# A change to a kernel

A Trainium2 kernel in Tile. Each change is traced through the code before it is run; then its result is given, and at the end why.

## The inputs

From the reference program:

~~~python
D_MODEL = 1024
BATCH = 1
SEQ = 256
DEPTH = 1
GDN_HEAD_K = 128
GDN_HEAD_V = 128
GDN_HEADS = D_MODEL // GDN_HEAD_V
GDN_CONV = 4
GDN_CHUNK = 64
GDN_QK_DIM = GDN_HEADS * GDN_HEAD_K
GDN_V_DIM = GDN_HEADS * GDN_HEAD_V
GDN_CONV_DIM = 2 * GDN_QK_DIM + GDN_V_DIM
ATT_HEAD_DIM = 128
ATT_HEADS = D_MODEL // ATT_HEAD_DIM
ATT_KV_HEADS = 2
ATT_Q_DIM = ATT_HEADS * ATT_HEAD_DIM
ATT_KV_DIM = ATT_KV_HEADS * ATT_HEAD_DIM
IDX_HEADS = 8
IDX_DIM = 64
TOPK_MAX = 256
Q_BLOCK = 128
ROPE_THETA = 500000.0
ROPE_FRACTION = 4
D_FF = 4 * D_MODEL
EPS = 1e-6
IN_SPLITS = (GDN_CONV_DIM, GDN_V_DIM, GDN_HEADS, GDN_HEADS,
             ATT_Q_DIM, ATT_KV_DIM, ATT_KV_DIM,
             IDX_HEADS * IDX_DIM, IDX_DIM, IDX_HEADS,
             D_MODEL, D_MODEL)
IN_PROJ_DIM = (GDN_CONV_DIM + GDN_V_DIM + 2 * GDN_HEADS + ATT_Q_DIM + 2 * ATT_KV_DIM
               + IDX_HEADS * IDX_DIM + IDX_DIM + IDX_HEADS + 2 * D_MODEL)
CHUNK = 64
HEAD_DIM = 64
N_RET_HEADS = 8
def setup_inputs(seed=0):
    out = dict(first_inputs(seed))
    for name, value in second_inputs(seed + 1).items():
        if name != "x":
            out[name + "_2"] = value
    return out
def setup_inputs(seed=0):
    import zlib
    import numpy as np
    out = dict(_drawn_inputs(seed))
    spreads = {}
    factors = {'gdn_norm_g': 7.23,
     'q_norm_g': 8.0,
     'k_norm_g': 8.0,
     'norm_mlp_g': 2.917,
     'g_mix_2': 4.637,
     'g_ret_out_2': 8.0,
     'g_fox_q_2': 8.0,
     'g_fox_k_2': 8.0,
     'g_xattn_2': 8.0,
     'g_mem_2': 8.0,
     'g_xq_2': 8.0,
     'g_xk_2': 8.0,
     'g_ffn_2': 15.438}
    for name, (base, spread) in spreads.items():
        noise = np.random.default_rng([zlib.crc32(name.encode()), seed]).standard_normal(out[name].shape)
        drawn = base * np.exp(spread * noise) if base else spread * noise
        out[name] = __import__('jax').numpy.asarray(drawn.astype(out[name].dtype))
    for name, factor in factors.items():
        out[name] = (out[name] * factor).astype(out[name].dtype)
    return out
~~~

## The kernel

This version passes the check below. Parts that the changes do not touch are left out, as marked.

~~~python
import math
from contextlib import ExitStack
import numpy as np
import concourse.bass as bass
import concourse.tile as tile
from concourse import mybir
F32 = mybir.dt.float32
F32R = mybir.dt.float32r
BF16 = mybir.dt.bfloat16
I32 = mybir.dt.int32
AF = mybir.ActivationFunctionType
OP = mybir.AluOpType
AX = mybir.AxisListType
PSUM = bass.MemoryType.PSUM
DRAM = bass.MemoryType.DRAM
D = 1024
S = 256
EPS = 1e-6
# ... lines 19 to 56 left out
    def rope(theta, rot):
        inv = np.float32(theta) ** (-np.arange(0, rot, 2, dtype=np.float32) / np.float32(rot))
        ang = (np.arange(S, dtype=np.float32)[:, None] * inv[None, :].astype(np.float32)).astype(np.float32)
        co, si = np.cos(ang), np.sin(ang)
        cc = np.concatenate([co, co], 1).reshape(2, 128, rot).transpose(1, 0, 2)
        ss = np.concatenate([-si, si], 1).reshape(2, 128, rot).transpose(1, 0, 2)
        return cc, ss
    for nm, theta, rot in (("a", 500000.0, 32), ("i", 500000.0, 16)):
        cc, ss = rope(theta, rot)
# ... lines 66 to 68 left out
    s_, t_ = np.arange(128)[:, None], np.arange(256)[None, :]
    ok = t_ // 64 >= s_ // 64
    dec = np.exp(lg[None, :, None] * np.abs(t_ - s_)[:, None, :]) * ok[:, None, :] * 64.0 ** -0.5
    cc, ss = rope(10000.0, 64)
    rot = np.concatenate([cc.reshape(128, 128), ss.reshape(128, 128)], 1).astype(np.float32)
    return c, dec.astype(np.float32).reshape(128, 2048), rot
class Kern:
    def __init__(self, tc, aps, dbg=None):
        self.tc, self.nc, self.a, self.dbg = tc, tc.nc, aps, dbg or {}
        self.V, self.S, self.G, self.T = tc.nc.vector, tc.nc.scalar, tc.nc.gpsimd, tc.nc.tensor
    def dump(self, name, ap):
        if name in self.dbg:
            self.nc.sync.dma_start(self.dbg[name], ap)
    def ps(self, shape, tag="ms"):
        return self.psum.tile(shape, F32, name=tag, tag=tag, bufs=BANKS[tag])
    def sm_tile(self, shape, name, bufs=2):
        return self.small.tile(shape, F32, name=name, tag=name, bufs=bufs)
    def rsqrt(self, v, shape, name):
        V = self.V
        y = self.sm_tile(shape, "rs_" + name)
        t = self.sm_tile(shape, "rt_" + name)
        V.tensor_scalar(y.bitcast(I32), v.bitcast(I32), -0.5, 1597463007.0, op0=OP.mult, op1=OP.add)
        for _ in range(3):
            V.tensor_tensor(t, y, y, op=OP.mult)
            V.scalar_tensor_tensor(t, t, -0.5, v, op0=OP.mult, op1=OP.mult)
            V.scalar_tensor_tensor(y, t, 1.5, y, op0=OP.add, op1=OP.mult)
        return y
    def mean_rsqrt(self, ss, n, shape, name, eps=EPS):
        v = self.sm_tile(shape, "rv_" + name)
        self.V.tensor_scalar(v, ss, 1.0 / n, eps, op0=OP.mult, op1=OP.add)
        return self.rsqrt(v, shape, name)
    def log1p(self, u, shape, name):
        V = self.V
# ... lines 102 to 104 left out
        V.tensor_scalar(s2, u, 2.0, None, op0=OP.add)
        V.reciprocal(s2, s2)
        V.tensor_tensor(s, u, s2, op=OP.mult)
        V.tensor_tensor(s2, s, s, op=OP.mult)
        V.tensor_scalar(q, s2, 1.0 / 17.0, None, op0=OP.mult)
        for k in range(7, 0, -1):
            V.scalar_tensor_tensor(q, q, 1.0 / (2 * k + 1), s2, op0=OP.add, op1=OP.mult)
# ... lines 112 to 134 stand in the diff
                    self.mm(pt[t][:, :n], xh[:, k0 + k, ts], h[:, k], k0 + k == 0, False)
                    self.mm(pt[t][:, :n], xl[:, k0 + k, ts], h[:, k], False, False)
            for t in range(2):
                ts = slice(t * 128, t * 128 + 128)
                for k in range(4):
                    self.mm(pt[t][:, :n], xh[:, k0 + k, ts], l[:, k], False, k0 + k == nk - 1)
        for t in range(2):
            evac(t, pt[t][:, :n])
    def dense_ch(self, xT, w, c0, n, evac, tag=("mm", "mm"), halves=False):
        xh, xl = xT
        pc = [self.piece(w[k0 * 128:(k0 + 4) * 128, c0:c0 + n], 4, n) for k0 in (0, 4)]
        if halves:
            pts = [self.ps([128, 2, 256], tag[j // 256]) for j in range(0, n, 256)]
            for i, (h, l) in enumerate(pc):
                for j, pt in enumerate(pts):
                    for m in range(2):
                        cs = slice(j * 256 + m * 128, j * 256 + m * 128 + 128)
# ... lines 152 to 171 left out
    def xT_tiles(self, where=None):
        pool, th, tl = where or (self.act, "hTh", "hTl")
        return (pool.tile([128, 8, 256], F32R, name="xTh", tag=th), pool.tile([128, 8, 256], F32R, name="xTl", tag=tl))
    def transposed(self, src, gcol=None, xT=None, half=None):
        xh, xl = xT = xT or self.xT_tiles()
# ... lines 177 to 192 left out
    def sumsq(self, src, name):
        ss = self.sm_tile([128, 2], "ss_" + name)
        for t in range(2):
            junk = self.tmp.tile([128, 1024], BF16, name="junk", tag=self.jtag, bufs=2 if self.jtag == "pT" else 1)
            self.S.activation(junk, src[:, t], AF.Square, accum_out=ss[:, t:t + 1])
        return ss
    def rope(self, x, cc, ss, nh, half, tag):
        G = self.G
        w = 2 * half
        t1 = self.tmp.tile([128, nh, w], F32, name="rp1", tag=self.rtag or "rp1", bufs=self.nw if self.rtag else 1)
        t2 = self.tmp.tile([128, nh, w], F32, name="rp2", tag=self.rtag or "rp2", bufs=self.nw if self.rtag else 1)
        def b(a):
            return a[:, None, :].to_broadcast([128, nh, a.shape[1]])
        G.tensor_tensor(t2[:, :, :half], x[:, :, half:w], b(ss[:, :half]), op=OP.mult)
        G.tensor_tensor(t2[:, :, half:], x[:, :, :half], b(ss[:, half:w]), op=OP.mult)
        G.tensor_tensor(t1, x[:, :, :w], b(cc), op=OP.mult)
        G.tensor_tensor(x[:, :, :w], t1, t2, op=OP.add)
    @staticmethod
    def bcast(v):
        return bass.AP(tensor=v.tensor, offset=v.offset, ap=[[0, 128], [1, v.shape[0]]])
    def load_x(self, eng):
        x = self.res.tile([128, 2, 1024], F32, name="x", tag="res")
        for t in range(2):
            eng.dma_start(x[:, t], self.a["x"][0, t * 128:t * 128 + 128, :])
        return x
    def mixer1(self, xin):
# ... lines 219 to 229 stand in the diff
        v88 = lambda x: x.rearrange("p a b -> p (a b)")[:, :704].rearrange("p (k n) -> p k n", k=8)
        wk = w.rearrange("(k p) n -> p k n", p=128)
        self.nc.sync.dma_start(v88(raw)[:, :, :16], wk[:, :, 4096:4112])
# ... lines 233 to 246 stand in the diff
        V.tensor_copy(nar, pq[:, :, :88])
        V.tensor_scalar(nar[:, :, 80:88], nar[:, :, 80:88], 8.0 ** -0.5 * 64.0 ** -0.5, None, op0=OP.mult)
        sh = [128, 2, 8]
        b8 = lambda ap: ap[:, None, :].to_broadcast(sh)
        xa = self.sm_tile(sh, "xa")
# ... lines 252 to 257 left out
        S.activation(na, self.r1["a_log"], AF.Exp)
        V.tensor_scalar(na, na, -1.0, None, op0=OP.mult)
        lp = self.log1p(ex[:, :, :8], sh, "g")
        gt = self.sm_tile(sh, "gt")
        V.scalar_tensor_tensor(gt, xa, 0.0, lp, op0=OP.max, op1=OP.add)
        V.tensor_tensor(gt, gt, b8(na), op=OP.mult)
# ... lines 264 to 270 stand in the diff
        V.tensor_copy(gc, pg)
        eg = self.sm_tile([128, 8], "eg")
        S.activation(eg, gc[:, 1], AF.Exp)
        neg = self.sm_tile([128, 8], "neg")
# ... lines 275 to 292 stand in the diff
        cw = self.p["conv_w"]
        ssk = self.sm_tile([128, 2, 8], "ssk")
        ssq = self.sm_tile([128, 2, 8], "ssq")
        st = {}
        def conv(ct, u, ys):
# ... lines 298 to 320 left out
        def chunk(base, which):
            def evac(j, pt):
                for m in range(2):
# ... lines 324 to 328 left out
                    else:
# ... lines 330 to 334 left out
                        for t in range(2):
                            T.transpose(p[:, t, m], y[:, t * 128:t * 128 + 128], self.ident)
                        if m == 1:
                            for t in range(2):
                                o = nv[:, t * 8 + h - 1:t * 8 + h + 1]
                                V.tensor_tensor(o, p[:, t], nk[:, t, h - 1:h + 1, None].to_broadcast([128, 2, 128]),
# ... lines 341 to 413 stand in the diff
                for j in range(4):
                    T.matmul(p[:, j], BT[:, 4 * g + j], TT[:, 4 * g + j], start=True, stop=True)
                V.tensor_tensor(PM[:, 4 * g:4 * g + 4], p, mask[:, None, :].to_broadcast([128, 4, 128]), op=OP.mult)
            for g in range(4):
                sl = slice(4 * g, 4 * g + 4)
                pt_ = self.ps([128, 4, 128], "lv")
                for u in range(4 * g, 4 * g + 4):
                    T.matmul(pt_[:, u - 4 * g], X[:, u], PM[:, u], start=True, stop=True)
                px = self.ps([128, 4, 128], "lv")
                for u in range(4 * g, 4 * g + 4):
                    T.matmul(px[:, u - 4 * g], PM[:, u], X[:, u], start=True, stop=True)
                V.tensor_tensor(TT[:, sl], TT[:, sl], pt_, op=OP.add)
                V.tensor_tensor(X[:, sl], X[:, sl], px, op=OP.add)
        def last(t):
            p = self.ps([128, 8, 64], "lv")
            for h in range(8):
                u = 8 * t + h
                T.matmul(p[64:, h], BT[:64, u, 64:], TT[:64, u, :64], start=True, stop=True)
            pm = PM[:, 8 * t:8 * t + 8, :64]
            V.tensor_copy(pm[64:], p[64:])
            p2 = self.ps([128, 8, 64], "lv")
            for h in range(8):
# ... lines 436 to 457 stand in the diff
                u = 8 * t + 4 * g + j
                T.matmul(p[:, j], X[:, u], nv[:, u], start=True, stop=True)
            V.tensor_tensor(out[:, 4 * g:4 * g + 4], p,
                            cj[:, t, 4 * g:4 * g + 4, None].to_broadcast([128, 4, 128]), op=OP.mult)
        def o_norm(t, g, o):
            hs = slice(4 * g, 4 * g + 4)
            junk = tmp.tile([128, 128], BF16, name="jk", tag="jk1", bufs=1)
            for j in range(4):
                S.activation(junk, o[:, j], AF.Square, accum_out=so[:, t, 4 * g + j:4 * g + j + 1])
            v = self.sm_tile([128, 4], "ov")
            V.tensor_tensor(v, cq[:, t, hs], cq[:, t, hs], op=OP.mult)
            V.tensor_tensor(v, v, so[:, t, hs], op=OP.mult)
# ... lines 470 to 484 stand in the diff
                                dec[:, 4 * g:4 * g + 4, None].to_broadcast([128, 4, 128]), op=OP.mult)
                p = self.ps([128, 4, 128], "lv")
                for j in range(4):
                    h = 4 * g + j
                    T.matmul(p[:, j], ktok[:, h], yd[:, h], start=True, stop=True)
                S.copy(S1[:, 4 * g:4 * g + 4], p)
            for g in range(2):
                p = self.ps([128, 4, 128], "lv")
# ... lines 493 to 503 left out
                p = self.ps([128, 4, 128], "lv")
# ... lines 505 to 508 left out
            for g in range(2):
                hs = slice(4 * g, 4 * g + 4)
                for t in range(2):
                    p = self.ps([128, 4, 128], "lv")
                    for j in range(4):
                        h = 4 * g + j
                        T.matmul(p[:, j], PT[:, 8 * t + h], (y0, y1)[t][:, h], start=True, stop=True)
                    if t:
                        V.tensor_tensor(oo[:, 1, hs], PM[:, hs], p, op=OP.add)
                    else:
                        S.copy(oo[:, 0, hs], p)
# ... lines 520 to 549 stand in the diff
                hs = [(b % 2) + 2 * (per * (b // 2) + j) for j in range(per)]
                p = self.ps([128, per, nk_])
                for j, h in enumerate(hs):
                    o = 64 * (h % 2)
                    T.matmul(p[:, j], iqT[o:o + 64, h // 2, t * 128:t * 128 + 128], iqT[o:o + 64, 4, :nk_],
# ... lines 555 to 568 left out
        av = b1.tile([128, 2, 256], F32, name="av")
        qT = b1.tile([128, 10, 256], F32, name="qT")
        def qk_evac(t, p, h0, n, gname):
            q = tmp.tile([128, 4, 128], F32, name="aq", tag="pre", bufs=2)
            S.copy(q[:, :n].rearrange("p h d -> p (h d)"), p)
            ss = self.sm_tile([128, 4], "aqs")
            junk = tmp.tile([128, 128], BF16, name="jk", tag="jk2", bufs=1)
            for j in range(n):
                S.activation(junk, q[:, j], AF.Square, accum_out=ss[:, j:j + 1])
            rr = self.mean_rsqrt(ss[:, :n], 128, [128, n], f"aq{n}")
            for j in range(n):
                V.scalar_tensor_tensor(q[:, j], q[:, j], rr[:, j:j + 1], self.r1[gname], op0=OP.mult, op1=OP.mult)
            self.rope(q[:, :n], c["acc"].rearrange("p (t r) -> p t r", t=2)[:, t],
                      c["ass"].rearrange("p (t r) -> p t r", t=2)[:, t], n, 16, f"a{n}")
# ... lines 583 to 602 stand in the diff
            js = slice(b * per, b * per + per)
            for j in range(per):
                V.tensor_tensor_reduce(e[:, j], p[:, j], am[t], 1.0, -3e38, op0=OP.add, op1=OP.max,
                                       accum_out=mx[:, b * per + j:b * per + j + 1])
            V.tensor_scalar(mx[:, js], mx[:, js], -sc_, None, op0=OP.mult)
# ... lines 608 to 619 stand in the diff
            V.tensor_copy(pT, pp)
            po = self.ps([128, per, 128])
            for j in range(per):
                kv = (4 * hg + b * per + j) // 4
                for s2 in range(t + 1):
                    T.matmul(po[:, j], pT[:, j * (t + 1) + s2], av[:, s2, kv * 128:kv * 128 + 128], start=s2 == 0,
# ... lines 626 to 673 stand in the diff
    def add_proj(self, xT, w, x, then):
        xh, xl = xT
        acc = [[self.ps([128, 512], g) for g in gs] for gs in (("mm", "mm"), ("mm", "lv"))]
        for i in range(2):
            for ch in range(2):
                sl = slice(ch * 512, ch * 512 + 512)
                h, l = self.piece(w[i * 512:i * 512 + 512, sl], 4, 512)
                for t in range(2):
                    ts = slice(t * 128, t * 128 + 128)
# ... lines 683 to 685 left out
                for t in range(2):
                    ts = slice(t * 128, t * 128 + 128)
# ... lines 688 to 694 left out
        V, S, G, a = self.V, self.S, self.G, self.a
# ... lines 696 to 698 left out
        acc = [[self.ps([128, 512], g) for g in gs] for gs in (("mm", "mm"), ("mm", "lv"))]
# ... lines 700 to 728 left out
        V = self.V
# ... lines 730 to 734 left out
        V.tensor_tensor(self.rm2, self.rm, self.rm, op=OP.mult)
        return self.transposed(mem, self.p["g_mem_2"], self.xT_tiles((self.xm, "mTh", "mTl")))
    def down(self, hid, w, r0, nk, acc, first, last, then=None):
        hh, hl = hid
        for ch in range(2):
# ... lines 740 to 754 left out
    def mixer2(self, x, hT, memT):
        V, S, G, T = self.V, self.S, self.G, self.T
        b2, tmp, c, a = self.b2, self.tmp, self.c, self.a
# ... lines 758 to 760 left out
        V.tensor_tensor(r2, r, r, op=OP.mult)
        dect = b2.tile([128, 8, 256], F32, name="dect", tag="dect")
        self.nc.gpsimd.dma_start(dect.rearrange("p h t -> p (h t)"), a["dec"])
        raw = self.wraw.tile([128, 4, 512], F32, name="raw", tag="raw")
        whi = self.whi.tile([128, 4, 512], F32R, name="whi", tag="whi")
# ... lines 766 to 770 left out
        pn = self.ps([128, 512], "mm")
# ... lines 772 to 777 left out
        pq = self.ps([128, 2, 8])
        for t in range(2):
            T.transpose(pq[:, t], fT[:8, t * 128:t * 128 + 128], self.ident[:8, :8])
        sh = [128, 2, 8]
# ... lines 782 to 788 left out
        V.scalar_tensor_tensor(lf, fx, 0.0, lf, op0=OP.min, op1=OP.subtract)
# ... lines 790 to 802 left out
            def f(t, p):
                q = tmp.tile([128, 8, 64], F32, name="rq", tag="w", bufs=self.nw)
                S.activation(q.rearrange("p h d -> p (h d)"), p, AF.Copy, scale=r[:, t:t + 1])
                self.rope(q, rot[:, 0, t], rot[:, 1, t], 8, 32, "r")
                pa = self.ps([128, 4, 128])
                qf = q.rearrange("p h d -> p (h d)")
                for j in range(4):
                    T.transpose(pa[:, j], qf[:, j * 128:j * 128 + 128], self.ident)
                S.copy(rT[nm][:, :, t * 128:t * 128 + 128], pa)
# ... lines 812 to 828 left out
                p = self.ps([128, 2, 256], "lv")
                p1 = self.ps([128, 2, 128], "lv")
# ... lines 831 to 868 left out
            fT_[nm] = b2.tile([128, 8, 256], F32, name=nm + "T", tag=nm + "T")
# ... lines 870 to 901 left out
                    p = self.ps([128, 2, nk_], "lv")
# ... lines 903 to 940 left out
                q = tmp.tile([128, 2, 256], F32, name="xh", tag="w", bufs=self.nw)
# ... lines 942 to 969 left out
        for ch in range(2):
            self.dense_tok(memT, a["w_xkv_2"], ch * 512, 512, xh_evac(xkT, ch, rm, rm2, "g_xk_2"))
        xT = self.xT_tiles()
# ... lines 973 to 976 left out
        V.tensor_tensor(rx2, rx, rx, op=OP.mult)
        xqT = b2.tile([128, 8, 256], F32, name="xqT", tag="fqT")
        for ch in range(2):
            self.dense_tok(xT, a["w_xq_2"], ch * 512, 512, xh_evac(xqT, ch, rx, rx2, "g_xq_2"))
        for ch in range(2):
# ... lines 982 to 1012 left out
        hT = self.xT_tiles()
# ... lines 1014 to 1016 left out
    def ffn2(self, x, hT):
        V, S, a, c = self.V, self.S, self.a, self.c
        r = self.mean_rsqrt(self.sumsq(x, "x"), D, [128, 2], "x")
        dg = self.tmp.tile([128, 2, 128], F32, name="dgr", tag="dgr", bufs=1)
# ... lines 1021 to 1027 left out
        acc = [[self.ps([128, 512], g) for g in gs] for gs in (("mm", "mm"), ("mm", "lv"))]
# ... lines 1029 to 1045 left out
        def then(ch):
            sl = slice(ch * 512, ch * 512 + 512)
# ... lines 1048 to 1052 left out
        for i, (c0, n) in enumerate(cuts):
# ... lines 1054 to 1056 left out
    def run(self):
        tc, nc, a = self.tc, self.nc, self.a
        with ExitStack() as ctx:
            E = ctx.enter_context
            self.consts = E(tc.tile_pool(name="consts", bufs=1))
            self.small = E(tc.tile_pool(name="small", bufs=2))
            self.psum = E(tc.tile_pool(name="psum", bufs=4, space=PSUM))
            self.dram = E(tc.tile_pool(name="dram", bufs=1, space=DRAM))
            self.wraw = E(tc.tile_pool(name="wraw", bufs=4))
            self.whi = E(tc.tile_pool(name="whi", bufs=2))
            self.wlo = E(tc.tile_pool(name="wlo", bufs=2))
            self.act = E(tc.tile_pool(name="act", bufs=1))
            self.res = E(tc.tile_pool(name="res", bufs=1))
            cst = self.consts.tile([128, CONST_N], F32, name="cst")
            par = self.consts.tile([128, PARAM_N], F32, name="par")
            self.c = {k: cst[:, lo:hi] for k, (lo, hi) in CONST.items()}
            self.p = {k: par[:, lo:hi] for k, (lo, hi) in PARAM.items()}
            self.ident = self.c["ident"]
# ... lines 1075 to 1086 stand in the diff
                self.xm = c23.enter_context(tc.tile_pool(name="xm", bufs=1))
                with ExitStack() as c2:
                    self.tmp = c2.enter_context(tc.tile_pool(name="tmp2", bufs=2))
                    self.jtag = "junk"
                    self.dump("x1", x)
                    hT, memT = self.mlp1(x, hT)
                    self.dump("x2", x)
                with ExitStack() as c3:
                    self.b2 = c3.enter_context(tc.tile_pool(name="b2", bufs=1))
                    self.tmp = c3.enter_context(tc.tile_pool(name="tmp3", bufs=2))
                    row = self.b2.tile([128, ROW2_N], F32, name="row2")
# ... lines 1098 to 1100 left out
                    hT = self.mixer2(x, hT, memT)
            with ExitStack() as c4:
                self.tmp = c4.enter_context(tc.tile_pool(name="tmp4", bufs=2))
# ... lines 1104 to 1111 left out
    par = []
# ... lines 1113 to 1138 left out
~~~

## The check

Each version is built for the chip and then run in the instruction-level simulator with its race detector on. The run must end, and the outputs must be finite and agree with the reference within bounds. A version can fail by a data race, a semaphore race, a deadlock, NaN or inf, wrong values, a read of memory that it has not written, or a refusal by the build. The simulator fills memory that was never written with NaN and refuses most reads of bytes that still belong to an earlier tile. Tile gives a tile its slot at its first write; tiles of one tag take their slots in the order in which the code first writes them, while other ready work may be reordered; a deadlock over slots is found when the kernel is built.

## Change 1, to the kernel above

~~~diff
--- before.py
+++ after.py
@@ -112,23 +112,26 @@
         V.scalar_tensor_tensor(q, q, 1.0, s, op0=OP.add, op1=OP.mult)
         V.tensor_scalar(q, q, 2.0, None, op0=OP.mult)
         return q
-    def piece(self, src, nk, ncols):
+    def piece(self, src, nk, ncols, parts=1):
         raw = self.wraw.tile([128, 4, 512], F32, name="raw", tag="raw")
         hi = self.whi.tile([128, 4, 512], F32R, name="whi", tag="whi")
         lo = self.wlo.tile([128, 4, 512], F32R, name="wlo", tag="wlo")
         r = raw[:, :nk, :ncols]
         h, l = hi[:, :nk, :ncols], lo[:, :nk, :ncols]
-        self.nc.sync.dma_start(r, src.rearrange("(k p) n -> p k n", p=128))
-        self.S.copy(h, r)
-        self.V.tensor_sub(l, r, h.bitcast(F32))
+        v = src.rearrange("(k p) n -> p k n", p=128)
+        for i in range(parts):
+            k = slice(i * nk // parts, (i + 1) * nk // parts)
+            self.nc.sync.dma_start(r[:, k], v[:, k])
+            self.S.copy(h[:, k], r[:, k])
+            self.V.tensor_sub(l[:, k], r[:, k], h[:, k].bitcast(F32))
         return h, l
     def mm(self, out, l, r, start, stop):
         self.T.matmul(out, l, r, start=start, stop=stop, skip_group_check=True)
-    def dense_tok(self, xT, w, c0, n, evac, nk=8):
+    def dense_tok(self, xT, w, c0, n, evac, nk=8, parts=1):
         xh, xl = xT
         pt = [self.ps([128, 512], "mm") for _ in range(2)]
         for k0 in range(0, nk, 4):
-            h, l = self.piece(w[k0 * 128:(k0 + 4) * 128, c0:c0 + n], 4, n)
+            h, l = self.piece(w[k0 * 128:(k0 + 4) * 128, c0:c0 + n], 4, n, parts)
             for t in range(2):
                 ts = slice(t * 128, t * 128 + 128)
                 for k in range(4):
@@ -219,11 +222,32 @@
         V, S, G, T = self.V, self.S, self.G, self.T
         b1, tmp, c, w = self.b1, self.tmp, self.c, self.a["w_in"]
         tri = c["tri"]
-        cs = lambda n: c[n][:, None, :].to_broadcast([128, 4, 128])
-        r = self.mean_rsqrt(self.sumsq(xin, "x"), D, [128, 2], "x")
-        for t in range(2):
-            V.tensor_scalar(xin[:, t], xin[:, t], r[:, t:t + 1], None, op0=OP.mult)
-        hT = self.transposed(xin, self.p["norm_mix_g"])
+        xh, xl = hT = self.xT_tiles()
+        g = self.p["norm_mix_g"]
+        for t in range(2):
+            ts = slice(t * 128, t * 128 + 128)
+            ss = self.sm_tile([128, 1], "ssx")
+            junk = tmp.tile([128, 1024], BF16, name="junk", tag=self.jtag, bufs=2)
+            S.activation(junk, xin[:, t], AF.Square, accum_out=ss)
+            r = self.mean_rsqrt(ss, D, [128, 1], f"x{t}")
+            V.tensor_scalar(xin[:, t], xin[:, t], r, None, op0=OP.mult)
+            for b in range(2):
+                p = self.ps([128, 4, 128])
+                for k in range(4):
+                    T.transpose(p[:, k], xin[:, t, (4 * b + k) * 128:(4 * b + k + 1) * 128], self.ident)
+                for k in range(4):
+                    kt = 4 * b + k
+                    S.activation(xh[:, kt, ts], p[:, k], AF.Copy, scale=g[:, kt:kt + 1])
+                    V.scalar_tensor_tensor(xl[:, kt, ts], p[:, k], g[:, kt:kt + 1], xh[:, kt, ts].bitcast(F32),
+                                           op0=OP.mult, op1=OP.subtract)
+        iqT = b1.tile([128, 5, 256], F32, name="iqT")
+        iqs = []
+        def idx_evac(t, p):
+            iq = tmp.tile([128, 10, 64], F32, name="iq", tag="pre", bufs=2)
+            S.copy(iq[:, :8].rearrange("p h d -> p (h d)"), p)
+            iqs.append(iq)
+        self.dense_tok(hT, w, 5648, 512, idx_evac, parts=2)
+        self.rest()
         raw = self.wraw.tile([128, 4, 512], F32, name="raw", tag="raw")
         whi = self.whi.tile([128, 4, 512], F32R, name="whi", tag="whi")
         wlo = self.wlo.tile([128, 4, 512], F32R, name="wlo", tag="wlo")
@@ -233,14 +257,14 @@
         self.nc.sync.dma_start(v88(raw)[:, :, 16:], wk[:, :, 6160:6232])
         S.copy(v88(whi), v88(raw))
         V.tensor_sub(v88(wlo), v88(raw), v88(whi).bitcast(F32))
-        pn = self.ps([128, 512], "mm")
+        pn = self.ps([128, 512], "lv")
         for k in range(8):
             self.mm(pn[:88, :256], v88(whi)[:, k], hT[0][:, k], k == 0, False)
             self.mm(pn[:88, :256], v88(whi)[:, k], hT[1][:, k], False, False)
             self.mm(pn[:88, :256], v88(wlo)[:, k], hT[0][:, k], False, k == 7)
         nT = tmp.tile([128, 256], F32, name="nT", tag="cacc")
         S.copy(nT[:88], pn[:88, :256])
-        pq = self.ps([128, 2, 128])
+        pq = self.ps([128, 2, 128], "lv")
         for t in range(2):
             T.transpose(pq[:, t, :88], nT[:88, t * 128:t * 128 + 128], self.ident[:88, :88])
         nar = b1.tile([128, 2, 88], F32, name="nar")
@@ -264,7 +288,7 @@
         beta = self.sm_tile(sh, "beta")
         V.tensor_scalar(beta, ex[:, :, 8:], 1.0, None, op0=OP.add)
         V.reciprocal(beta, beta)
-        pg = self.ps([128, 2, 8])
+        pg = self.ps([128, 2, 8], "lv")
         for t in range(2):
             T.matmul(pg[:, t], tri, gt[:, t], start=True, stop=True)
         gc = self.sm_tile(sh, "gc")
@@ -275,18 +299,33 @@
         V.tensor_scalar(neg, eg, -1.0, None, op0=OP.mult)
         W = b1.tile([128, 16, 128], F32, name="W", tag="WX")
         for q in range(4):
-            pb = self.ps([128, 4, 128])
+            pb = self.ps([128, 4, 128], "lv")
             for j in range(4):
-                u = 4 * q + j
-                t, h = divmod(u, 8)
-                T.matmul(pb[:, j], gt[:, t, h:h + 1].to_broadcast([128, 128]), tri, start=True, stop=True)
+                t, h = divmod(4 * q + j, 8)
+                T.transpose(pb[:, j], gc[:, t, h:h + 1].to_broadcast([128, 128]), self.ident)
             for j in range(4):
-                u = 4 * q + j
-                t, h = divmod(u, 8)
-                V.scalar_tensor_tensor(W[:, u], pb[:, j], gc[:, t, h:h + 1], c["cmT"], op0=OP.subtract, op1=OP.min)
+                t, h = divmod(4 * q + j, 8)
+                V.scalar_tensor_tensor(W[:, 4 * q + j], pb[:, j], gc[:, t, h:h + 1], c["cmT"], op0=OP.subtract,
+                                       op1=OP.min)
             S.activation(W[:, 4 * q:4 * q + 4], W[:, 4 * q:4 * q + 4], AF.Exp)
         dec = self.sm_tile([128, 8], "dec")
         V.tensor_copy(dec, W[:, 0:8, 127])
+        def idx_rest(t):
+            iq = iqs[t]
+            V.tensor_copy(iq[:, 8], nar[:, t, 16:80])
+            self.rope(iq[:, :9], c["icc"].rearrange("p (t r) -> p t r", t=2)[:, t],
+                      c["iss"].rearrange("p (t r) -> p t r", t=2)[:, t], 9, 8, "i")
+            G.tensor_copy(iq[:, 9], iq[:, 8])
+            iqf = iq.rearrange("p h d -> p (h d)")
+            pa = self.ps([128, 4, 128])
+            pb = self.ps([128, 128])
+            for j in range(5):
+                o = pa[:, j] if j < 4 else pb
+                T.transpose(o, iqf[:, j * 128:j * 128 + 128], self.ident)
+            S.copy(iqT[:, :4, t * 128:t * 128 + 128], pa)
+            V.tensor_copy(iqT[:, 4, t * 128:t * 128 + 128], pb)
+        for t in range(2):
+            idx_rest(t)
         yt = [b1.tile([128, 8, 2, 128], F32, name=f"yqk{t}", tag=("zg", "yqk1")[t]) for t in range(2)]
         ktok = b1.tile([128, 8, 128], F32, name="ktok")
         nv = b1.tile([128, 16, 128], F32, name="nv", tag="nv")
@@ -341,73 +380,72 @@
                                                 op=OP.mult)
                             st[2] = None
             return evac
-        for ch in (2, 3):
-            self.dense_ch(hT, w, ch * 512, 512, chunk(ch * 4, 0))
-        vk = self.sm_tile(sh, "vk")
-        V.tensor_scalar(vk, ssk, EPS, None, op0=OP.add)
-        rk = self.rsqrt(vk, sh, "k")
-        nk = self.sm_tile(sh, "nk")
-        V.tensor_tensor(nk, vk, rk, op=OP.mult)
-        cj = self.sm_tile(sh, "cj")
-        V.tensor_tensor(cj, rk, rk, op=OP.mult)
-        V.tensor_tensor(cj, cj, beta, op=OP.mult)
-        cn = self.sm_tile(sh, "cn")
-        V.tensor_scalar(cn, cj, -1.0, None, op0=OP.mult)
-        for ch in (0, 1):
-            self.dense_ch(hT, w, ch * 512, 512, chunk(ch * 4, 1))
+        def k_factors():
+            vk = self.sm_tile(sh, "vk")
+            V.tensor_scalar(vk, ssk, EPS, None, op0=OP.add)
+            rk = self.rsqrt(vk, sh, "k")
+            nk = self.sm_tile(sh, "nk")
+            V.tensor_tensor(nk, vk, rk, op=OP.mult)
+            cj = self.sm_tile(sh, "cj")
+            V.tensor_tensor(cj, rk, rk, op=OP.mult)
+            V.tensor_tensor(cj, cj, beta, op=OP.mult)
+            cn = self.sm_tile(sh, "cn")
+            V.tensor_scalar(cn, cj, -1.0, None, op0=OP.mult)
+            return nk, cj, cn
         BT = b1.tile([128, 16, 128], F32, name="BT", tag="BT")
         PT = b1.tile([128, 16, 128], F32, name="PT")
-        for t in range(2):
-            for hp in range(4):
-                p = self.ps([128, 2, 2, 128])
-                for m in range(2):
-                    h = 2 * hp + m
-                    T.matmul(p[:, m], yt[t][:, h, 0], yt[t][:, h], start=True, stop=True)
-                for m in range(2):
-                    u = t * 8 + 2 * hp + m
-                    V.scalar_tensor_tensor(BT[:, u], p[:, m, 0], cn[:, t, 2 * hp + m:2 * hp + m + 1], W[:, u],
-                                           op0=OP.mult, op1=OP.mult)
-                u = t * 8 + 2 * hp
-                V.tensor_tensor(PT[:, u:u + 2], p[:, :, 1], W[:, u:u + 2], op=OP.mult)
+        def products(t, dst, which):
+            for g in range(2):
+                p = self.ps([128, 4, 128], "lv")
+                for m in range(4):
+                    h = 4 * g + m
+                    T.matmul(p[:, m], yt[t][:, h, 0], yt[t][:, h, which], start=True, stop=True)
+                u = t * 8 + 4 * g
+                if which == 0:
+                    for m in range(4):
+                        V.scalar_tensor_tensor(dst[:, u + m], p[:, m], cn[:, t, 4 * g + m:4 * g + m + 1], W[:, u + m],
+                                               op0=OP.mult, op1=OP.mult)
+                else:
+                    V.tensor_tensor(dst[:, u:u + 4], p, W[:, u:u + 4], op=OP.mult)
         bd = c["bd"]
-        dg = tmp.tile([128, 16, 16], F32, name="dg", tag="dg", bufs=1)
-        V.tensor_scalar(dg, BT[:, :, 0:16], bd[:, 0:1], None, op0=OP.mult)
-        for b in range(1, 8):
-            V.scalar_tensor_tensor(dg, BT[:, :, 16 * b:16 * b + 16], bd[:, b:b + 1], dg, op0=OP.mult, op1=OP.add)
-        d1 = self.dram.tile([16, 128, 16], F32, name="d1")
-        d2 = self.dram.tile([2, 16, 128, 16], F32, name="d2")
-        self.nc.gpsimd.dma_start(d1.rearrange("u p i -> p u i"), dg)
-        L = tmp.tile([128, 16, 16], F32, name="L", tag="sco")
-        self.nc.gpsimd.dma_start(L.rearrange("q j i -> q (j i)"),
-                                 d1.rearrange("u p i -> (u p i)").rearrange("(q e) -> q e", q=128))
-        TB = tmp.tile([128, 2, 16, 16], F32, name="TB", tag="tb", bufs=1)
-        sc = tmp.tile([128, 16, 16], F32, name="scr", tag="dg", bufs=1)
-        T0 = TB[:, 0]
-        V.memset(T0.rearrange("q i c -> q (i c)"), 0.0)
-        V.memset(T0.rearrange("q i c -> q (i c)")[:, ::17], 1.0)
-        for i in range(1, 16):
-            V.tensor_tensor(sc[:, :i, :i], T0[:, :i, :i].rearrange("q j c -> q c j"),
-                            L[:, :i, i][:, None, :].to_broadcast([128, i, i]), op=OP.mult)
-            V.tensor_reduce(T0[:, i, :i], sc[:, :i, :i], axis=AX.X, op=OP.add)
-        V.tensor_copy(TB[:, 1], T0.rearrange("q i c -> q c i"))
-        self.nc.gpsimd.dma_start(d2.rearrange("m u p i -> m (u p i)").rearrange("m (q e) -> q m e", q=128),
-                                 TB.rearrange("q m i c -> q m (i c)"))
-        cb = tmp.tile([128, 2, 16, 16], F32, name="cb", tag="tb", bufs=1)
-        for m in range(2):
-            self.nc.gpsimd.dma_start(cb[:, m], d2[m].rearrange("u p i -> p u i"))
-        for ch in (4, 5):
-            self.dense_ch(hT, w, ch * 512, 512, chunk(ch * 4, 2))
-        self.dump("nv", nv)
-        TT = b1.tile([128, 16, 128], F32, name="TT", tag="TT")
-        X = b1.tile([128, 16, 128], F32, name="X", tag="WX")
-        bdb = bd[:, None, :, None].to_broadcast([128, 8, 8, 16])
-        for t in range(2):
-            us = slice(8 * t, 8 * t + 8)
-            V.tensor_tensor(X[:, us].rearrange("p u (b i) -> p u b i", b=8),
-                            cb[:, 1, us][:, :, None, :].to_broadcast([128, 8, 8, 16]), bdb, op=OP.mult)
-            G.tensor_tensor(TT[:, us].rearrange("p u (b i) -> p u b i", b=8),
-                            cb[:, 0, us][:, :, None, :].to_broadcast([128, 8, 8, 16]), bdb, op=OP.mult)
-        PM = b1.tile([128, 16, 128], F32, name="PM", tag="zg")
+        def blocks():
+            dg = tmp.tile([128, 16, 16], F32, name="dg", tag="dg", bufs=1)
+            V.tensor_scalar(dg, BT[:, :, 0:16], bd[:, 0:1], None, op0=OP.mult)
+            for b in range(1, 8):
+                V.scalar_tensor_tensor(dg, BT[:, :, 16 * b:16 * b + 16], bd[:, b:b + 1], dg, op0=OP.mult, op1=OP.add)
+            d1 = self.dram.tile([16, 128, 16], F32, name="d1")
+            d2 = self.dram.tile([2, 16, 128, 16], F32, name="d2")
+            G.dma_start(d1.rearrange("u p i -> p u i"), dg)
+            L = tmp.tile([128, 16, 16], F32, name="L", tag="L", bufs=1)
+            G.dma_start(L.rearrange("q j i -> q (j i)"),
+                        d1.rearrange("u p i -> (u p i)").rearrange("(q e) -> q e", q=128))
+            TB = tmp.tile([128, 2, 16, 16], F32, name="TB", tag="tb", bufs=1)
+            sc = tmp.tile([128, 16, 16], F32, name="scr", tag="dg", bufs=1)
+            T0 = TB[:, 0]
+            V.memset(T0.rearrange("q i c -> q (i c)"), 0.0)
+            V.memset(T0.rearrange("q i c -> q (i c)")[:, ::17], 1.0)
+            for i in range(1, 16):
+                V.tensor_tensor(sc[:, :i, :i], T0[:, :i, :i].rearrange("q j c -> q c j"),
+                                L[:, :i, i][:, None, :].to_broadcast([128, i, i]), op=OP.mult)
+                V.tensor_reduce(T0[:, i, :i], sc[:, :i, :i], axis=AX.X, op=OP.add)
+            V.tensor_copy(TB[:, 1], T0.rearrange("q i c -> q c i"))
+            G.dma_start(d2.rearrange("m u p i -> m (u p i)").rearrange("m (q e) -> q m e", q=128),
+                        TB.rearrange("q m i c -> q m (i c)"))
+            cb = tmp.tile([128, 2, 16, 16], F32, name="cb", tag="tb", bufs=1)
+            for m in range(2):
+                G.dma_start(cb[:, m], d2[m].rearrange("u p i -> p u i"))
+            return cb
+        def expand(cb):
+            TT = b1.tile([128, 16, 128], F32, name="TT", tag="TT")
+            X = b1.tile([128, 16, 128], F32, name="X", tag="WX")
+            bdb = bd[:, None, :, None].to_broadcast([128, 8, 8, 16])
+            for t in range(2):
+                us = slice(8 * t, 8 * t + 8)
+                V.tensor_tensor(X[:, us].rearrange("p u (b i) -> p u b i", b=8),
+                                cb[:, 1, us][:, :, None, :].to_broadcast([128, 8, 8, 16]), bdb, op=OP.mult)
+                G.tensor_tensor(TT[:, us].rearrange("p u (b i) -> p u b i", b=8),
+                                cb[:, 0, us][:, :, None, :].to_broadcast([128, 8, 8, 16]), bdb, op=OP.mult)
+            return TT, X
         def level(mask):
             for g in range(4):
                 p = self.ps([128, 4, 128], "lv")
@@ -436,22 +474,14 @@
                 u = 8 * t + h
                 T.matmul(p2[:64, h], pm[64:, h], X[64:, u, 64:], start=True, stop=True)
             S.copy(X[:64, 8 * t:8 * t + 8, 64:], p2[:64])
-        level(c["e32"])
-        level(c["e64"])
-        for t in range(2):
-            last(t)
-        self.dump("X", X)
-        yy = b1.tile([128, 16, 128], F32, name="yy", tag="TT")
-        ys = b1.tile([128, 16, 128], F32, name="ys", tag="BT")
-        y0, y1, yd, S1 = yy[:, :8], yy[:, 8:], ys[:, :8], ys[:, 8:]
-        cq = self.sm_tile(sh, "cq")
-        V.tensor_scalar(cq, ssq, EPS, None, op0=OP.add)
-        cq = self.rsqrt(cq, sh, "q")
-        V.tensor_scalar(cq, cq, 128.0 ** -0.5, None, op0=OP.mult)
         so = self.sm_tile(sh, "so")
         of = self.sm_tile(sh, "of")
-        gb = self.res.tile([128, 2, 1024], F32, name="gb", tag="res")
-        oo = b1.tile([128, 2, 8, 128], F32, name="oo", tag="nv")
+        def q_factors():
+            cq = self.sm_tile(sh, "cq")
+            V.tensor_scalar(cq, ssq, EPS, None, op0=OP.add)
+            cq = self.rsqrt(cq, sh, "q")
+            V.tensor_scalar(cq, cq, 128.0 ** -0.5, None, op0=OP.mult)
+            return cq
         def solve(t, g, out):
             p = self.ps([128, 4, 128], "lv")
             for j in range(4):
@@ -470,15 +500,11 @@
             V.tensor_scalar(v, v, 1.0 / 128, EPS, op0=OP.mult, op1=OP.add)
             f = self.rsqrt(v, [128, 4], "o")
             V.tensor_tensor(of[:, t, hs], f, cq[:, t, hs], op=OP.mult)
-        def merge(g, zg):
-            sl = slice(g * 512, g * 512 + 512)
-            for t in range(2):
-                for j in range(4):
-                    h = 4 * g + j
-                    z = zg[:, t, h * 128:(h + 1) * 128]
-                    V.scalar_tensor_tensor(z, oo[:, t, h], of[:, t, h:h + 1], z, op0=OP.mult, op1=OP.mult)
-                V.tensor_tensor(zg[:, t, sl], zg[:, t, sl], gb[:, t, sl], op=OP.add)
         def gdn():
+            yy = b1.tile([128, 16, 128], F32, name="yy", tag="TT")
+            ys = b1.tile([128, 16, 128], F32, name="ys", tag="BT")
+            y0, y1, yd, S1 = yy[:, :8], yy[:, 8:], ys[:, :8], ys[:, 8:]
+            oo = b1.tile([128, 2, 8, 128], F32, name="oo", tag="nv")
             for g in range(2):
                 solve(0, g, y0)
                 V.tensor_tensor(yd[:, 4 * g:4 * g + 4], y0[:, 4 * g:4 * g + 4],
@@ -520,30 +546,13 @@
             for g in range(2):
                 for t in range(2):
                     o_norm(t, g, oo[:, t, 4 * g:4 * g + 4])
-        gdn()
-        zg = b1.tile([128, 2, 1024], F32, name="zg", tag="zg")
-        iqT = b1.tile([128, 5, 256], F32, name="iqT")
-        def idx_evac(t, p):
-            iq = tmp.tile([128, 10, 64], F32, name="iq", tag="pre", bufs=2)
-            S.copy(iq[:, :8].rearrange("p h d -> p (h d)"), p)
-            V.tensor_copy(iq[:, 8], nar[:, t, 16:80])
-            self.rope(iq[:, :9], c["icc"].rearrange("p (t r) -> p t r", t=2)[:, t],
-                      c["iss"].rearrange("p (t r) -> p t r", t=2)[:, t], 9, 8, "i")
-            G.tensor_copy(iq[:, 9], iq[:, 8])
-            iqf = iq.rearrange("p h d -> p (h d)")
-            pa = self.ps([128, 4, 128])
-            pb = self.ps([128, 128])
-            for j in range(5):
-                o = pa[:, j] if j < 4 else pb
-                T.transpose(o, iqf[:, j * 128:j * 128 + 128], self.ident)
-            S.copy(iqT[:, :4, t * 128:t * 128 + 128], pa)
-            V.tensor_copy(iqT[:, 4, t * 128:t * 128 + 128], pb)
+            return oo
         am = {}
         def index(t):
             nk_ = 128 * (t + 1)
             per = 512 // nk_
             cm = c["cm2"][:, 256 - nk_:]
-            sco = tmp.tile([128, 256], F32, name="sco", tag="sco")
+            sco = tmp.tile([128, 256], F32, name="sco", tag="sco", bufs=1)
             s_ = sco[:, :nk_]
             V.tensor_copy(s_, cm)
             for b in range(8 // per):
@@ -583,20 +592,22 @@
             pa = self.ps([128, 4, 128])
             for j in range(n):
                 T.transpose(pa[:, j], q[:, j], self.ident)
-            V.tensor_copy(qT[:, h0:h0 + n, t * 128:t * 128 + 128], pa[:, :n])
+            S.copy(qT[:, h0:h0 + n, t * 128:t * 128 + 128], pa[:, :n])
         def kv_evac(t, p):
-            V.tensor_copy(av[:, t], p[:, 256:])
+            S.copy(av[:, t], p[:, 256:])
             qk_evac(t, p[:, :256], 8, 2, "k_norm_g")
+        def aq(ch):
+            self.dense_tok(hT, w, 4112 + 512 * ch, 512, lambda t, p: qk_evac(t, p, 4 * ch, 4, "q_norm_g"))
         sc_ = 128.0 ** -0.5
-        att = {}
+        sa = {}
         def scores(t, hg, b):
             nk_ = 128 * (t + 1)
             per = 512 // nk_
             if b == 0:
-                att[t, hg] = self.sm_tile([128, 4], "amx"), self.sm_tile([128, 4], "asm")
-            mx, sm = att[t, hg]
-            p = self.ps([128, per, nk_], "lv")
-            e = att[t, hg, b] = tmp.tile([128, per, nk_], F32, name="ae", tag="ae", bufs=2)
+                sa[t, hg] = self.sm_tile([128, 4], "amx"), self.sm_tile([128, 4], "asm")
+            mx, sm = sa[t, hg]
+            p = self.ps([128, per, nk_])
+            e = sa[t, hg, b] = tmp.tile([128, per, nk_], F32, name="ae", tag="ae", bufs=2)
             for j in range(per):
                 h = 4 * hg + b * per + j
                 T.matmul(p[:, j], qT[:, h, t * 128:t * 128 + 128], qT[:, 8 + h // 4, :nk_], start=True, stop=True)
@@ -608,12 +619,12 @@
             for j in range(per):
                 i = b * per + j
                 S.activation(e[:, j], e[:, j], AF.Exp, bias=mx[:, i:i + 1], scale=sc_, accum_out=sm[:, i:i + 1])
-        def values(t, hg, b):
+        def values(t, hg, b, att):
             nk_ = 128 * (t + 1)
             per = 512 // nk_
-            mx, sm = att[t, hg]
-            e = att[t, hg, b]
-            pp = self.ps([128, 4, 128], "lv")
+            mx, sm = sa[t, hg]
+            e = sa[t, hg, b]
+            pp = self.ps([128, 4, 128])
             for i in range(4):
                 T.transpose(pp[:, i], e.rearrange("p a b -> p (a b)")[:, i * 128:i * 128 + 128], self.ident)
             pT = tmp.tile([128, 4, 128], F32, name="pT", tag="pT", bufs=2)
@@ -626,48 +637,89 @@
                              stop=s2 == t, skip_group_check=True)
             js = slice(b * per, b * per + per)
             V.reciprocal(sm[:, js], sm[:, js])
-            for j in range(per):
-                i = b * per + j
-                h = 4 * hg + i
-                gs = gb[:, t, h * 128:h * 128 + 128]
-                V.scalar_tensor_tensor(gs, po[:, j], sm[:, i:i + 1], gs, op0=OP.mult, op1=OP.mult)
+            h = 4 * hg + b * per
+            V.tensor_tensor(att[:, t, h * 128:(h + per) * 128].rearrange("p (h d) -> p h d", h=per), po,
+                            sm[:, js, None].to_broadcast([128, per, 128]), op=OP.mult)
+        def dk(ch):
+            self.dense_ch(hT, w, ch * 512, 512, chunk(ch * 4, (1, 0, 2)[ch // 2]))
+        self.dense_tok(hT, w, 5136, 512, kv_evac)
+        dk(2)
+        dk(3)
+        nk, cj, cn = k_factors()
+        for t in range(2):
+            products(t, BT, 0)
+        cb = blocks()
+        aq(0)
+        for t in range(2):
+            index(t)
+        dk(0)
+        aq(1)
+        dk(1)
+        for t in range(2):
+            products(t, PT, 1)
+        cq = q_factors()
+        TT, X = expand(cb)
+        PM = b1.tile([128, 16, 128], F32, name="PM", tag="zg")
+        level(c["e32"])
+        dk(4)
+        dk(5)
+        self.dump("nv", nv)
+        level(c["e64"])
+        for t in range(2):
+            last(t)
+        self.dump("X", X)
+        ga = self.res.tile([128, 2, 1024], F32, name="ga", tag="res")
+        att = self.res.tile([128, 2, 1024], F32, name="att", tag="res")
+        def ga_evac(ch):
+            return lambda t, p: S.copy(ga[:, t, ch * 512:ch * 512 + 512], p)
+        def gb_evac(ch):
+            def f(t, p):
+                s_ = tmp.tile([128, 512], F32, name="sgb", tag="ae", bufs=2)
+                S.activation(s_, p, AF.Sigmoid)
+                a_ = att[:, t, ch * 512:ch * 512 + 512]
+                G.tensor_tensor(a_, a_, s_, op=OP.mult)
+            return f
+        steps = [(t, hg, b) for hg in range(2) for t in range(2) for b in range(t + 1)]
+        def attend(ks):
+            for k in ks:
+                if k == 0:
+                    scores(*steps[0])
+                if k + 1 < len(steps):
+                    scores(*steps[k + 1])
+                values(*steps[k], att)
+        attend(range(3))
+        oo = gdn()
+        attend(range(3, 6))
+        for ch in range(2):
+            self.dense_tok(hT, w, 6232 + 512 * ch, 512, ga_evac(ch))
+        for ch in range(2):
+            self.dense_tok(hT, w, 7256 + 512 * ch, 512, gb_evac(ch))
+        og = b1.tile([128, 2, 1024], F32, name="og", tag="yqk1")
+        for ch in range(2):
+            for t in range(2):
+                gs = ga[:, t, ch * 512:ch * 512 + 512]
+                S.activation(gs, gs, AF.Sigmoid)
+                gs = gs.rearrange("p (h d) -> p h d", h=4)
+                G.tensor_tensor(gs, gs, self.r1["gdn_norm_g"][:, None, :].to_broadcast([128, 4, 128]), op=OP.mult)
+                for j in range(4):
+                    h = 4 * ch + j
+                    V.scalar_tensor_tensor(og[:, t, h * 128:h * 128 + 128], oo[:, t, h], of[:, t, h:h + 1], gs[:, j],
+                                           op0=OP.mult, op1=OP.mult)
+        mg = b1.tile([128, 2, 1024], F32, name="mg", tag="zg")
         def z_evac(ch):
             def f(t, p):
-                S.activation(zg[:, t, ch * 512:ch * 512 + 512], p, AF.Silu)
-                z = zg[:, t, ch * 512:ch * 512 + 512].rearrange("p (h d) -> p h d", h=4)
-                G.tensor_tensor(z, z, self.r1["gdn_norm_g"][:, None, :].to_broadcast([128, 4, 128]), op=OP.mult)
+                sl = slice(ch * 512, ch * 512 + 512)
+                s_ = tmp.tile([128, 512], F32, name="sz", tag="ae", bufs=2)
+                S.activation(s_, p, AF.Silu)
+                V.tensor_tensor(s_, s_, og[:, t, sl], op=OP.mult)
+                V.tensor_tensor(mg[:, t, sl], s_, att[:, t, sl], op=OP.add)
             return f
-        def ga_evac(ch):
-            def f(t, p):
-                s_ = tmp.tile([128, 512], F32, name="sga", tag="ae", bufs=2)
-                S.activation(s_, p, AF.Sigmoid)
-                z = zg[:, t, ch * 512:ch * 512 + 512]
-                G.tensor_tensor(z, z, s_, op=OP.mult)
-            return f
-        def gb_evac(ch):
-            return lambda t, p: S.activation(gb[:, t, ch * 512:ch * 512 + 512], p, AF.Sigmoid)
-        self.dense_tok(hT, w, 5648, 512, idx_evac)
-        for t in range(2):
-            index(t)
-        self.dense_tok(hT, w, 5136, 512, kv_evac)
-        for ch in range(2):
-            self.dense_tok(hT, w, 4112 + 512 * ch, 512, lambda t, p, ch=ch: qk_evac(t, p, 4 * ch, 4, "q_norm_g"))
-        for ch in range(2):
-            self.dense_tok(hT, w, 7256 + 512 * ch, 512, gb_evac(ch))
-        steps = [(t, hg, b) for hg in range(2) for t in range(2) for b in range(t + 1)]
-        scores(*steps[0])
-        for k, st_ in enumerate(steps):
-            if k + 1 < len(steps):
-                scores(*steps[k + 1])
-            values(*st_)
         mT = self.xT_tiles((b1, "WX", "TT"))
         for ch in range(2):
             self.dense_tok(hT, w, 3072 + 512 * ch, 512, z_evac(ch))
-            self.dense_tok(hT, w, 6232 + 512 * ch, 512, ga_evac(ch))
-            merge(ch, zg)
-            self.transposed(zg, None, mT, ch)
-        self.dump("merged", zg)
-        x1 = self.load_x(self.nc.gpsimd)
+            self.transposed(mg, None, mT, ch)
+        self.dump("merged", mg)
+        x1 = self.load_x(G)
         hT = self.xT_tiles()
         self.add_proj(mT, self.a["w_out"], x1, lambda h: self.transposed(x1, self.p["norm_mlp_g"], hT, h))
         return x1, hT
@@ -1075,12 +1127,17 @@
             with ExitStack() as c1:
                 self.b1 = c1.enter_context(tc.tile_pool(name="b1", bufs=1))
                 self.tmp = c1.enter_context(tc.tile_pool(name="tmp1", bufs=2))
-                xin = self.load_x(nc.scalar)
-                nc.scalar.dma_start(cst, a["cst"])
-                nc.scalar.dma_start(par, a["par"])
+                xin = self.res.tile([128, 2, 1024], F32, name="x", tag="res")
+                nc.sync.dma_start(xin[:, 0], a["x"][0, :128, :])
+                nc.sync.dma_start(cst[:, :128], a["cst"][:, :128])
+                nc.sync.dma_start(par, a["par"])
+                nc.sync.dma_start(xin[:, 1], a["x"][0, 128:, :])
                 row = self.b1.tile([128, ROW1_N], F32, name="row1")
-                nc.scalar.dma_start(row, self.bcast(a["row1"]))
                 self.r1 = {k: row[:, lo:hi] for k, (lo, hi) in ROW1.items()}
+                def rest():
+                    nc.sync.dma_start(row, self.bcast(a["row1"]))
+                    nc.sync.dma_start(cst[:, 128:], a["cst"][:, 128:])
+                self.rest = rest
                 self.rtag, self.jtag = None, "pT"
                 x, hT = self.mixer1(xin)
             with ExitStack() as c23:
~~~

### Trace

1. Hunks in order.
 - `piece`/`dense_tok`: `parts` splits the DMA, copy and subtract along k; tags raw/whi/wlo.
 - `mixer1` head: per-half norm, transposes into ms banks, `iqT`, `idx_evac` (tag "pre"), and `self.rest()`.
 - `pn`, `pq`, `pg`, `pb` move to PSUM tag "lv". The decay row comes from a transpose of `gc`. `idx_rest` is added.
 - `k_factors`, `products`, `blocks`, `expand` become functions; `L` gets its own tag, bufs=1.
 - `level`/`last` calls, `cq`, `gb` and `merge` are removed or moved. `gdn` now makes `yy` (TT), `ys` (BT), `oo` (nv).
 - `sco` gets bufs=1. Attention evacuations move to ScalarE, and scores/values move to the default PSUM tag.
 - `ga` and `att`, both `self.res` tag "res"; `og` tag "yqk1"; `mg` tag "zg"; new order of projections.
 - `run`: `xin`, `cst`, `par` and `row` are loaded on sync, with two transfers deferred into `rest`.

2. `piece` with parts=2, nk=4: i=0 gives slice(0,2), i=1 gives slice(2,4). With parts=1 it gives slice(0,4). The view `v` is [128,4,n] and `v[:, k]` has the shape of `r[:, k]`. All four k rows of h and l are written before the matmuls read them. Coverage is complete.

3. `mixer1` head, t=0: `ss` [128,1] is filled by the `accum_out`, and `r` [128,1] is the scalar operand. For b=0, kt runs 0..3; for b=1, 4..7. Columns of `xin` are (4b+k)*128, up to 1024. For t=1, `ts` is 128..256. Every element of `xh` and `xl` is written. The VectorE instruction reads one PSUM tensor, `p[:, k]`, and one SBUF tensor, `xh`, so the Trainium skill's limit of one PSUM tensor input holds. ScalarE and VectorE reading one bank is a collision hazard, but here the VectorE op reads `xh[:, kt, ts]`, and Tile orders same-bank pairs within a tensor.

4. Who writes `ident` and `g` before the first transpose? `cst[:, :128]` and `par` are loaded before `mixer1`. The position of `ident` inside CONST is in left-out lines; a 128-column first load fits a 128x128 identity. `tri`, `cmT`, `bd`, `icc` and `r1` are first read after `self.rest()`, which is called right after the first `dense_tok`. The writes precede those reads in code order, so Tile records the dependency.

5. Tag "pre", bufs=2: `idx_evac` takes slots for t=0 and t=1, and both stay live until `idx_rest`. Is a third "pre" tile first written between them? The printed lines between are the narrow projection (tag "cacc"), the gates and W, none with "pre". `kv_evac` comes after `idx_rest(1)`. `iq[:, 9]` is written by the GpSimd copy before the fifth transpose reads columns 512..640. `nar` is written before `idx_rest`. No cycle here.

6. The decay row: the old matmul gave out[m,n] = sum_p gt[p]·tri[p,n], the cumulative sum at n. The new transpose of the broadcast of `gc` gives out[m,n] = gc[n], where `gc` is `tri` applied to `gt`. These are the same numbers. The stationary operand was already a zero-step broadcast, and its partition dim still steps one row.

7. `products(t, dst, which)`: g=0 gives h 0..3 and u = 8t; g=1 gives u = 8t+4. Output [128,4,128] fp32 is 2048 bytes, one bank. `which`=0 needs the k halves, written by `dk(2)`, `dk(3)`. `which`=1 needs q, written by `dk(0)`, `dk(1)`. The map (1,0,2)[ch//2] gives 1 for ch 0,1, then 0 for 2,3 and 2 for 4,5, as before. `nk` is a local of `mixer1` assigned after `k_factors()`, and the v chunk that reads it as a closure runs later, in `dk(4)`.

8. Slots of b1. "WX": W is last read in `products(t, PT, 1)`, then X is first written in `expand`, then `mT[0]` after `gdn`. "zg": yt[0] is last read by the PT products, PM starts in `level`, and `mg` comes after `gdn`. "yqk1": yt[1] may be read in left-out `gdn` lines; `og` follows `gdn`. "TT" and "BT": `last` is the final reader of TT and BT, then `yy` and `ys` are first written in `gdn`. "tb": cb waits for TB, whose last reader is the d2 DMA. "dg" behaves likewise. Each of these chains moves forward.

9. Tag "ae", bufs=2, over six steps: scores 0, scores 1, values 0, scores 2, values 1, scores 3, values 2, then `gdn`, scores 4, values 3, and so on. At most two are live. `sgb` and `sz` come after values 5. Each fits.

10. Tag "res": how many slots has it? `self.res = E(tc.tile_pool(name="res", bufs=1))`, a line the diff does not alter. Both `ga = self.res.tile([128, 2, 1024], F32, name="ga", tag="res")` and `att = self.res.tile([128, 2, 1024], F32, name="att", tag="res")` pass no `bufs`. So there is one slot for `xin`, `ga`, `att` and `x1`. The old code held only one at a time: `xin`, then `gb`, then `x1`.

11. First writes in the new order: `xin` is released after its normalised halves are transposed. `att` is first written by `V.tensor_tensor(att[:, t, ...], po, ...)` in `values` of step 0, inside `attend(range(3))`, and takes the slot. `ga` is first written by `S.copy(ga[:, t, ch * 512:ch * 512 + 512], p)` in `ga_evac(0)`, after `attend(range(3, 6))`. It needs `att` released.

12. When is `att` released? Its accessors include `G.tensor_tensor(a_, a_, s_, op=OP.mult)` in `gb_evac` and, last, `V.tensor_tensor(mg[:, t, sl], s_, att[:, t, sl], op=OP.add)` in `z_evac(1)`. That add takes `s_`, which was multiplied by `og[:, t, sl]`. `og` is computed from `gs[:, j]`, a view of `ga`. So ga's first write waits for the release of `att`, the release waits for the add, the add waits for `og`, and `og` waits for `ga`. With `att` holding the slot, the cycle is closed by data, so no reordering of the later work breaks it.

13. Could the tile() order rescue it, `ga` being created first? The slot goes at the first write, and even with `ga` first the two lives still overlap: `att` must be written before the add, while `ga` is read for `og`, and both gb and attention work precede it in code. With one slot and `att` written first, the cycle holds.

14. Remaining: a space refusal. `sco` drops one 1 KiB slot and `L` adds 1 KiB; the small tags add a few hundred bytes. Total unformable from printed lines, and the growth is small. PSUM totals depend on left-out BANKS, but no tag is added there.

15. Weighing: no operand fault or unwritten read appears in the printed lines. The two overlapping "res" tiles in a one-slot pool are met on every schedule, and slot cycles are detected at the build. The forecast is a deadlock over the "res" slot between `att` and `ga`, with a small remainder for a build refusal met earlier.

Verdict before the run: it deadlocks (chance of passing: 4 in 100).

### Result

The version deadlocked.

~~~text
DeadlockException: Deadlock detected!
Tile whi_2690 (needed by I-2693, InstTensorCopy from kernel.py::125) is waiting for a slot of tag 'whi' (without tag= or offset=, a tile's tag is its name) of pool 'whi' (bufs=2); all of that tag's slots are held by whi_2626, whi_2656.
Tile ga_2216 (needed by I-2621, InstTensorCopy from kernel.py::674) is waiting for a slot of tag 'res' of pool 'res' (bufs=1); all of that tag's slots are held by att_2217.
Tile mm_2624 (needed by I-2639, InstMatmult from kernel.py::129) is waiting for a slot of tag 'mm' (without tag= or offset=, a tile's tag is its name) of pool 'psum' (bufs=3); all of that tag's slots are held by mm_2559, mm_2560, mm_2623.
Tile raw_2853 (needed by I-2856, InstDMACopy from kernel.py::124) is waiting for a slot of tag 'raw' (without tag= or offset=, a tile's tag is its name) of pool 'wraw' (bufs=4); all of that tag's slots are held by raw_2689, raw_2719, raw_2757, raw_2787.
If the tiles on a line above must be live at the same time, raise bufs= for their tag or give some of them another tag.
  line 1192, in kernel: with tile.TileContext(nc, **TC) as tc:
~~~

## Trying a fix

Steps 10 to 12 found this: ga_2216, written at line 674, waits for tag 'res' (bufs=1), held by att_2217; the other waits likely follow. `ga` needs another slot; `BT` matches its 8 KiB and falls free when `gdn` ends, before that write.

~~~diff
--- before.py
+++ after.py
@@ -669,5 +669,5 @@
             last(t)
         self.dump("X", X)
-        ga = self.res.tile([128, 2, 1024], F32, name="ga", tag="res")
+        ga = b1.tile([128, 2, 1024], F32, name="ga", tag="BT")
         att = self.res.tile([128, 2, 1024], F32, name="att", tag="res")
         def ga_evac(ch):
~~~

Tag "res" now carries `xin`, `att`, `x1` in turn, and "BT" carries `BT`, `ys`, `ga`. `ys` is local to `gdn`, so its release does not depend on `ga`; both tiles hold 2048 fp32 per partition, so the patch adds no space. What stays open is the split constant load, which needs `ident` in its first 128 columns, and the small new tags in a pool total that cannot be formed. Neither looks likely to fail. Chance of passing: 85 in 100.

The patched version passed the check.

The run confirms that moving `ga` into "BT" ends the slot cycle and that nothing else in the build or the simulator stops the patched version, which was not run on a chip. The patch cures the fault and keeps the change. It adds an order: the first write of `ga` now waits for the last use of `ys` in `gdn`. The forecast's worry about `ident` was a guess at left-out lines.

## Why change 1 failed

The rule that decides the case is that a slot goes to a tile at its first write and stays taken until that tile's last accessor. The first half is the check's stated rule, and the message bears it out: `ga` has the lower number, yet `att` holds the slot. The second half is how Tile releases a tile.

Before the change the one slot was enough, because `xin`, `gb` and `x1` used it one after another.

On a chip. The build stops while the instructions are being ordered, so no program exists and nothing reaches a chip.

The trace in hindsight. The forecast reached the true cause. Step 12 decided it, and steps 10 and 11 supplied the single slot and the first writes.

One claim in step 13 does not hold. With `ga` written first the two lives need not overlap: the printed lines give no data path from `att` to `og`, so `ga` could be released after `og`, and `att` written then. The deadlock rests on `att` being written first. The code writes it first, and Tile keeps that order for tiles of one tag, so no reordering changes it.

Steps 4, 8 and 14 rested partly on left-out lines: the place of `ident` in CONST, parts of `gdn`, and BANKS. The patched version keeps all those lines, so its pass settles those doubts for the check, including the space sum with "res" at one slot.

To carry over. When a change adds a tile to a tag, or moves the first write or an access of one, count the tag's slots and find the first write and all accesses of each of its tiles. If all of the tag's slots are held, and the release of every tile that holds one waits, through data or through another tag's slot, for a later tile of the tag that has none, the build deadlocks.
